# A change to a kernel

A Trainium2 kernel in Tile for eight cores. Each change is traced through the code before it is run; then its result is given, and at the end why.

## The inputs

From the reference program:

~~~python
D_MODEL = 1024
BATCH = 1
SEQ = 512
DEPTH = 1
DEC_BATCH = 1
DEC_SEQ = 512
PAST_LEN = 128
MIX_WIDTH = D_MODEL
MLA_WIDTH = MIX_WIDTH // 2
POOL_WIDTH = MIX_WIDTH - MLA_WIDTH
N_HEADS = 8
QK_NOPE_DIM = 64
QK_ROPE_DIM = 32
QK_HEAD_DIM = QK_NOPE_DIM + QK_ROPE_DIM
V_HEAD_DIM = MLA_WIDTH // N_HEADS
Q_LORA_RANK = D_MODEL // 4
KV_LORA_RANK = D_MODEL // 8
ROPE_THETA = 10000.0
Q_BLOCK = 128
POOL_WINDOWS = (2, 4, 8, 16)
N_POOL_GROUPS = len(POOL_WINDOWS)
POOL_GROUP_DIM = POOL_WIDTH // N_POOL_GROUPS
IN_WIDTH = Q_LORA_RANK + KV_LORA_RANK + QK_ROPE_DIM + POOL_WIDTH
D_FF = 2816
CONV_WIDTH = 3
PLE_DIM = 256
EPS = 1e-6
kernel_name = 'hybrid_mla_pool_encoder'
_drawn_inputs = setup_float32
def setup_float32(seed: int = 0) -> dict:
    key = jax.random.key(0)
    ks = jax.random.split(key, 24)
    f32 = jnp.float32
    def nrm(k, shape, fan_in):
        return jax.random.normal(k, shape, f32) * (fan_in ** -0.5)
    def gain(k, shape):
        return 1.0 + 0.05 * jax.random.normal(k, shape, f32)
    L = DEPTH
    return {
        'x_prompt': jax.random.normal(ks[0], (BATCH, SEQ, D_MODEL), f32),
        'x_sample': jax.random.normal(ks[1], (DEC_BATCH, DEC_SEQ, D_MODEL), f32),
        'p_prompt': jax.random.normal(ks[2], (DEPTH, BATCH, SEQ, PLE_DIM), f32),
        'p_sample': jax.random.normal(ks[3], (DEPTH, DEC_BATCH, DEC_SEQ, PLE_DIM), f32),
        'norm1': gain(ks[4], (L, D_MODEL)),
        'w_in': nrm(ks[5], (L, D_MODEL, IN_WIDTH), D_MODEL),
        'q_a_norm': gain(ks[6], (L, Q_LORA_RANK)),
        'w_q_b': nrm(ks[7], (L, Q_LORA_RANK, N_HEADS, QK_HEAD_DIM), Q_LORA_RANK),
        'kv_a_norm': gain(ks[8], (L, KV_LORA_RANK)),
        'w_kv_b': nrm(ks[9], (L, KV_LORA_RANK, N_HEADS, QK_NOPE_DIM + V_HEAD_DIM), KV_LORA_RANK),
        'pool_w': nrm(ks[10], (L, N_POOL_GROUPS, POOL_GROUP_DIM, POOL_GROUP_DIM), POOL_GROUP_DIM),
        'pool_scale': gain(ks[11], (L, POOL_WIDTH)),
        'w_out': nrm(ks[12], (L, MIX_WIDTH, D_MODEL), MIX_WIDTH),
        'norm2': gain(ks[13], (L, D_MODEL)),
        'w_up': nrm(ks[14], (L, D_MODEL, 2 * D_FF), D_MODEL),
        'conv_w': nrm(ks[15], (L, CONV_WIDTH, 2 * D_FF), CONV_WIDTH),
        'conv_b': 0.02 * jax.random.normal(ks[16], (L, 2 * D_FF), f32),
        'w_down': nrm(ks[17], (L, D_FF, D_MODEL), D_FF),
        'norm3': gain(ks[18], (L, D_MODEL)),
        'w_ple_gate': nrm(ks[19], (L, D_MODEL, D_MODEL), D_MODEL),
        'b_ple_gate': 0.02 * jax.random.normal(ks[20], (L, D_MODEL), f32),
        'w_ple_proj': nrm(ks[21], (L, PLE_DIM, D_MODEL), PLE_DIM),
        'final_norm': gain(ks[22], (D_MODEL,)),
    }
def setup_float32(seed=0):
    import zlib
    import numpy as np
    out = dict(_drawn_inputs(seed))
    spreads = {}
    factors = {'q_a_norm': 8.0,
     'kv_a_norm': 8.0,
     'conv_b': 18.047,
     'norm3': 200.0,
     'b_ple_gate': 200.0,
     'pool_scale': 8.0,
     'norm2': 6.879,
     'p_prompt': 2.794,
     'p_sample': 2.796,
     'w_ple_gate': 3.976,
     'w_ple_proj': 2.785}
    for name, (base, spread) in spreads.items():
        noise = np.random.default_rng([zlib.crc32(name.encode()), seed]).standard_normal(out[name].shape)
        drawn = base * np.exp(spread * noise) if base else spread * noise
        out[name] = __import__('jax').numpy.asarray(drawn.astype(out[name].dtype))
    for name, factor in factors.items():
        out[name] = (out[name] * factor).astype(out[name].dtype)
    return out
def setup_inputs():
    return {k: jnp.asarray(v).astype(jnp.bfloat16) for k, v in setup_float32(0).items()}
~~~

## The kernel

This version passes the check below. Parts that the changes do not touch are left out, as marked.

~~~python
import numpy as np
import ml_dtypes
from concourse import bass, mybir, libnrt
BF = mybir.dt.bfloat16
F32 = mybir.dt.float32
E = mybir.EngineType
ACT = mybir.ActivationFunctionType
OP = mybir.AluOpType
AX = mybir.AxisListType
EPS = 1e-6
NT = 128
D = 1024
FT = 11
WINDOWS = (2, 4, 8, 16)
def input_shard_spec():
    r4 = ("core_b", "hbm")
    return {
        "x_prompt": (None, r4, None),
        "x_sample": (None, r4, None),
        "p_prompt": (None, None, r4, None),
        "p_sample": (None, None, r4, None),
        "w_down": (None, "hbm", None),
    }
# ... lines 24 to 43 left out
def _rope_table():
    inv = 1.0 / (10000.0 ** (np.arange(0, 32, 2, dtype=np.float32) / 32))
    ang = np.arange(512, dtype=np.float32)[:, None] * inv[None, :]
    cos = np.cos(np.concatenate([ang, ang], -1))
    sin = np.sin(np.concatenate([-ang, ang], -1))
    return np.concatenate([cos, sin], -1).reshape(4, 128, 64).astype(np.float32)
def _masks():
    m = np.zeros((4, 128, 34), np.float32)
    for r in range(4):
        c, half = r & 1, r >> 1
        for i, v in enumerate((half == 1 and c == 0, half == 0 and c == 1, half == 1 and c == 1, half == 0 and c == 0)):
            m[r, :, 2 + 8 * i:10 + 8 * i] = v
        m[r, :, 0] = c == 1
        m[r, :, 1] = c == 0
    return m
def _peers(arm):
    rank = int(arm.logical) % 8
    base = int(arm.logical) - rank
    me = libnrt.logical_to_physical_core_id(int(arm.logical))
    out = []
    for q in range(8):
        ph = libnrt.logical_to_physical_core_id(base + q)
        out.append((ph % 8, arm.pa.rid, libnrt.get_dma_mask_from_physical(me, ph)))
    return rank, out
def kernel(tc, ins, outs):
# ... lines 69 to 75 left out
    d_sm = nc.inline_tensor(np.tile(np.eye(64, dtype=np.float32), (2, 2)), "t_sm")
    d_id = nc.inline_tensor(np.eye(128, dtype=np.float32).astype(bf), "t_id")
    order = {E.PE, E.Activation, E.DVE, E.Pool, E.SP}
    with tc.sbuf_pool(name="sb", bufs=1) as sb, tc.sbuf_pool(name="wk", bufs=3) as wk, \
            tc.psum_pool(name="ps", bufs=8) as pp:
        def S(shape, dt, name, tag=None):
            return sb.tile(list(shape), dt, name=name, tag=tag or name)
        def PS():
            return pp.tile([128, 512], F32, tag="ps", name="ps")
        def PT():
            return pp.tile([128, 1024], BF, tag="ps", name="pt")
        def dep(i, on, why):
            tc.add_manual_dep(i.ins, on.ins.name, mybir.DependencyInfo(
                mybir.DependencyClass.Sync, mybir.DependencyReason.DATA), reason=why)
        def after(i, on):
            dep(i, on, "predicated load of the same tile")
        flight = []
        def bulk(out, in_, depth=4, **kw):
            d = nc.sync.dma_start(out=out, in_=in_, **kw)
            if len(flight) >= depth:
                dep(d, flight[-depth], "bounded number of bulk loads in flight")
            flight.append(d)
            return d
# ... lines 99 to 104 left out
        def win(eng, k):
            eng.dma_start(out=w_in[:, k:k + 2, 0:416], in_=wi[:, k:k + 2, 0:416])
        def vload(t, o, nm, n):
            nc.gpsimd.dma_start(out=t[o:o + n, :], in_=ins[nm][0].rearrange("(k p) -> k p", p=128))
        pid = nc.sync.partition_id()
        x = S([128, D], BF, "x")
        xd = nc.sync.dma_start(out=x[:], in_=ins["x_prompt"][0], cond=pid < 4)
        xd2 = nc.sync.dma_start(out=x[:], in_=ins["x_sample"][0], cond=pid >= 4)
        tc.declare_no_dep(xd2.ins, xd.ins, reason="exactly one of the two loads runs on a core")
        sched = tc.manual_schedule(engines=order)
        sched.__enter__()
# ... lines 116 to 120 left out
        nc.scalar.preload_act_table_set("natural_log_exp_and_others")
        win(nc.sync, 2)
        win(nc.sync, 4)
        win(nc.sync, 6)
        vload(vec2, 0, "norm2", 8)
        vload(vec2, 8, "norm3", 8)
        vload(vec2, 16, "pool_scale", 4)
        rr = pid % 4
        w_kv = S([128, 8, 128], BF, "w_kv")
        w_q = S([128, 2, 8, 96], BF, "w_q")
        rope = S([128, 64], F32, "rope")
        bulk(rope[:], d_rope[bass.ds(rr, 1), :, :].rearrange("a p f -> (a p) f"))
        bulk(w_kv[:], ins["w_kv_b"][0])
        bulk(w_q[:], ins["w_q_b"][0].rearrange("(k p) h d -> p k h d", p=128))
        for k in range(0, 8, 2):
            bulk(w_in[:, k:k + 2, 416:928], wi[:, k:k + 2, 416:928])
        tA = S([128, 4, 128], BF, "tA")
        g_a = bulk(tA[:], d_a[bass.ds(rr, 1), :, :].rearrange("a p (g q) -> (a p) g q", g=4))
        tAh = S([16, 4, 128], BF, "tAh")
        bulk(tAh[:], d_ah[bass.ds(rr, 1), :, :].rearrange("a p (g q) -> (a p) g q", g=4))
        pool_w = S([128, 4, 128], BF, "pool_w")
        bulk(pool_w[:], ins["pool_w"][0].rearrange("g c d -> c g d"))
        cc_ = (pid % 2) * (FT * 128)
        msk = S([128, 34], F32, "msk")
        bulk(msk[:], d_mask[bass.ds(rr, 1), :, :].rearrange("a p f -> (a p) f"))
        cvr = S([4, 2, FT * 128], BF, "cvr", "tcv")
        bulk(cvr[0:3], ins["conv_w"][0].rearrange("a (h f) -> a h f", h=2)[:, :, bass.ds(cc_, FT * 128)])
        bulk(cvr[3:4], ins["conv_b"][0:1].rearrange("a (h f) -> a h f", h=2)[:, :, bass.ds(cc_, FT * 128)])
        w_out = S([128, 8, D], BF, "w_out", "tw16")
        wo = ins["w_out"][0].rearrange("(k p) n -> p k n", p=128)
        for k in (4, 5, 6, 7, 0, 1, 2, 3):
            bulk(w_out[:, k, :], wo[:, k, :])
        w_up = [[S([128, 8, 256 if i < 5 else 128], BF, f"w_up{h}{i}") for i in range(6)] for h in range(2)]
        wu = ins["w_up"][0].rearrange("(k p) n -> p k n", p=128)
        for i in range(6):
            n = 256 if i < 5 else 128
            for k in ((0, 4), (4, 8)) if i < 5 else ((0, 8),):
                for h in range(2):
                    g_d = bulk(w_up[h][i][:, k[0]:k[1]], wu[:, k[0]:k[1], bass.ds(cc_ + h * 2816 + i * 256, n)])
                    if (i, k[0], h) == (4, 0, 0):
                        g_u = g_d
        w_dn = [S([128, 7, D], BF, "w_dn0", "twin"), S([128, 4, D], BF, "w_dn1")]
        wd = ins["w_down"][0].rearrange("(k p) n -> p k n", p=128)
        for k in range(FT):
            bulk(w_dn[k // 7][:, k % 7, :], wd[:, k, :])
        pin = S([128, 256], BF, "pin")
        pd = bulk(pin[:], ins["p_prompt"][0, 0], cond=pid < 4)
        w_pp = S([128, 2, D], BF, "w_pp")
        bulk(w_pp[:], ins["w_ple_proj"][0].rearrange("(k p) n -> p k n", p=128))
        pd2 = bulk(pin[:], ins["p_sample"][0, 0], cond=pid >= 4)
        tc.declare_no_dep(pd2.ins, pd.ins, reason="exactly one of the two loads runs on a core")
        bL = S([128, 512], BF, "bL")
        fnL = S([128, 512], BF, "fnL")
        for c in range(2):
            bulk(bL[64 * c:64 * c + 64], ins["b_ple_gate"][0, c * 512:(c + 1) * 512].partition_broadcast(64))
            bulk(fnL[64 * c:64 * c + 64], ins["final_norm"][c * 512:(c + 1) * 512].partition_broadcast(64))
        sm = S([128, 128], F32, "sm")
        bulk(sm[:], d_sm[:, :])
        w_pg = S([128, 8, D], BF, "w_pg", "tw16")
        wg = ins["w_ple_gate"][0].rearrange("(k p) n -> p k n", p=128)
        for k in range(8):
            bulk(w_pg[:, k, :], wg[:, k, :])
        ones = S([128, 128], BF, "ones")
        nc.vector.memset(ones[:], 1.0)
        wrm = S([128, 512], BF, "wrm")
        nc.vector.memset(wrm[:], 0.0)
        epsb = S([128, 1], F32, "epsb")
        nc.vector.memset(epsb[:], EPS)
        mhalf = S([128, 1], F32, "mhalf")
        nc.gpsimd.memset(mhalf[:], -0.5)
        qrbd = S([128, 8, 128], BF, "qrbd")
        nc.gpsimd.memset(qrbd[:], 0.0)
        kT = S([128, 4, 3, 128], BF, "kT")
        uh = S([16, 512], BF, "uh")
        hh = S([128, 2, 8, 130], BF, "hh")
        nc.gpsimd.memset(hh[:, 0], 0.0)
        hbuf = S([128, 8], BF, "hbuf")
        rpart = [S([128, 512], BF, f"rpart{i}") for i in range(2)]
        fin = [S([128, 8, 512], BF, f"fin{i}") for i in range(2)]
        ss = S([128, 4], F32, "ss")
        rstd = S([128, 4], F32, "rstd")
        mse = S([128, 4], F32, "mse")
        junk = S([128, D], BF, "junk")
        with tc.collective(replica_groups=[list(range(8))],
                           shared_outs=[kT[:], uh[:], hh[:], hbuf[:], rpart[0][:], rpart[1][:], fin[0][:], fin[1][:]], sems=8) as cc:
            s_kv, s_uh, s_hh, s_hb = cc.sems[:4]
            s_rp, s_fin = cc.sems[4:6], cc.sems[6:8]
            def send(pr, q, dst, src, sem, mask=None):
                pnc, rid, m = pr[q]
                m = m if mask is None else mask
                cc.remote_dma(dst, src, remote_sem=sem, pid=pnc, routing_id=rid, dma_engine_mask=m)
            def arms():
                for arm in tc.SwitchCoreId([E.Pool], n=128):
                    R, pr = _peers(arm)
                    yield R, R % 4, R // 4 * 4, pr
            def tr(out, in_, id_=None):
                return nc.tensor.transpose(out, in_, ident[:] if id_ is None else id_)
            gv = S([128, 31], F32, "gv")
            warm = PS()
            def warmup(n):
                for _ in range(n):
                    nc.tensor.matmul(warm[:], wrm[:, 0:128], wrm[:], start=True, stop=True)
            warmup(7)
            G1, GQ, GKV, G2, G3, GP = 0, 8, 10, 11, 19, 27
            def G(i):
                return gv[:, i:i + 1]
            xth = S([128, 8, 128], BF, "xth", "txth")
            xtl = S([128, 8, 128], BF, "xtl", "txtl")
            gps = PT()
            tr(gps[:, 0:8], vec1[:, :], ident[0:8, 0:8])
            nc.vector.tensor_copy(gv[:, 0:8], gps[:, 0:8])
            xtp = [PT() for _ in range(4)]
            for k in range(8):
                after(tr(xtp[k // 2][:, (k % 2) * 128:(k % 2) * 128 + 128], x[:, k * 128:(k + 1) * 128]), xd)
            ckp = PS()
            cqp = [PS(), PS()]
            for b in range(4):
                for k in (2 * b, 2 * b + 1):
                    v = xtp[b][:, (k % 2) * 128:(k % 2) * 128 + 128]
                    nc.scalar.activation(xth[:, k, :], v, ACT.Copy, scale=G(G1 + k))
                for k in (2 * b, 2 * b + 1):
                    v = xtp[b][:, (k % 2) * 128:(k % 2) * 128 + 128]
                    nc.vector.scalar_tensor_tensor(xtl[:, k, :], v, G(G1 + k), xth[:, k, :], OP.mult, OP.subtract)
                for part, xt in ((0, xth), (1, xtl)):
                    for k in (2 * b, 2 * b + 1):
                        st, sp = (k == 0 and part == 0), (k == 7 and part == 1)
                        nc.tensor.matmul(ckp[:, 0:128], w_in[:, k, 256:384], xt[:, k, :], start=st, stop=sp)
                        if b < 3:
                            for t in range(2):
                                nc.tensor.matmul(cqp[t][:, 0:128], w_in[:, k, t * 128:(t + 1) * 128], xt[:, k, :], start=st, stop=False)
            after(nc.scalar.activation(junk[:], x[:], ACT.Square, accum_out=ss[:, 0:1]), xd)
            w_kk = S([128, 8, 64], BF, "w_kk")
            nc.gpsimd.tensor_copy(w_kk[:], w_kv[:, :, 0:64])
            w_qn = S([128, 2, 8, 64], BF, "w_qn")
            e1 = S([128, 1], F32, "e1")
            ebc = S([128, 128], BF, "ebc")
            nc.gpsimd.tensor_copy(w_qn[:], w_q[:, :, :, 0:64])
            nc.vector.tensor_scalar(e1[:], ss[:, 0:1], EPS / D, EPS * EPS, OP.mult, OP.add)
            nc.vector.tensor_scalar(ebc[:], ones[:], e1[:], None, OP.mult)
            def rsq(i, n=D):
                nc.scalar.activation(mse[:, i:i + 1], ss[:, i:i + 1], ACT.Ln, bias=epsb[:], scale=1.0 / n)
                nc.scalar.activation(rstd[:, i:i + 1], mse[:, i:i + 1], ACT.Exp, scale=-0.5)
            sqk = S([128, 128], BF, "sqk")
            nc.scalar.activation(sqk[:], ckp[:, 0:128], ACT.Square, scale=float(128 ** -0.5))
# ... lines 265 to 323 left out
            def vmm(sl):
                vp = PS()
                nc.tensor.matmul(vp[:], kT[:, sl, 0, :], w_kv[:, :, 64:128], start=True, stop=True)
                return vp
# ... lines 328 to 346 left out
            def umm(ks):
                for k in ks:
                    nc.tensor.matmul(up_[:, :], xth[:, k, :], w_in[:, k, 416:928], start=k == 0, stop=k == 7)
# ... lines 350 to 380 left out
            for R, r, b4, pr in arms():
                send(pr, b4 + (r + 1) % 4, uh[0:8, :], u[120:128, :], s_uh)
                send(pr, b4 + (r + 3) % 4, uh[8:16, :], u[0:8, :], s_uh)
            cc.wait_inc(s_kv, 48, acquire=[kT[:]])
            nmx = S([128, 8], F32, "nmx")
            nbs = S([128, 8], F32, "nbs")
            rsum = S([128, 8], F32, "rsum")
            P, PTs, tps = {}, {}, {}
            def smm(h):
                sp = PS()
                for n, (a, b) in enumerate(((qa[:, 0, h % 2, h // 2], 0), (qa[:, 0, h % 2, h // 2], 1), (qa[:, 1, h % 2, h // 2], 0), (qrbd[:, h], 2))):
                    nc.tensor.matmul(sp[:], a, kT[:, :, b, :], start=n == 0, stop=n == 3)
                return sp
            def smax(h, sp):
                nc.vector.tensor_reduce(nmx[:, h:h + 1], sp[:], AX.X, OP.max, negate=True)
                nc.vector.tensor_tensor(nbs[:, h:h + 1], nmx[:, h:h + 1], scq, OP.mult)
                P[h] = wk.tile([128, 512], BF, tag="P", name="P")
                nc.scalar.activation(P[h][:], sp[:], ACT.Exp, bias=nbs[:, h:h + 1], scale=scq, accum_out=rsum[:, h:h + 1])
            def ptr(h):
                tps[h] = PT()
                for c in range(4):
                    tr(tps[h][:, c * 128:(c + 1) * 128], P[h][:, c * 128:(c + 1) * 128])
            def pev(h):
                PTs[h] = wk.tile([128, 512], BF, tag="PTs", name="PTs")
                (nc.scalar.copy if h % 2 else nc.vector.tensor_copy)(PTs[h][:], tps[h][:, 0:512])
            def pv(h):
                for c in range(4):
                    nc.tensor.matmul(o_ps[:, h * 64:(h + 1) * 64], PTs[h][:, c * 128:(c + 1) * 128], v_all[:, c, h * 64:(h + 1) * 64], start=c == 0, stop=c == 3)
# ... lines 409 to 412 left out
            def onorm(h0, n):
                sl = slice(h0 * 64, (h0 + n) * 64)
                nc.vector.reciprocal(rinv[:, h0:h0 + n], rsum[:, h0:h0 + n])
                nc.vector.tensor_tensor(o_sb[:, sl].rearrange("p (h d) -> p h d", h=n), o_ps[:, sl].rearrange("p (h d) -> p h d", h=n),
                                        rinv[:, h0:h0 + n].unsqueeze(2).to_broadcast([128, n, 64]), OP.mult)
            def otr(c0, n, eng):
                op = PT()
                for c in range(n):
                    tr(op[:, c * 128:c * 128 + 128], o_sb[:, (c0 + c) * 128:(c0 + c + 1) * 128])
                eng(mixT[:, c0:c0 + n, :], op[:, 0:n * 128].rearrange("p (a b) -> p a b", a=n))
            def xomm(ks, n, st=False, sp=False):
                for k in ks:
                    nc.tensor.matmul(xo[n][:], mixT[:, k, :], w_out[:, k, n * 512:(n + 1) * 512], start=st and k == ks[0], stop=sp and k == ks[-1])
            for h in range(8 + 2):
# ... lines 427 to 429 left out
                if h < 3:
                    (nc.scalar.copy, nc.vector.tensor_copy)[h % 2](v_all[:, h + 1, :], vmm(h + 1)[:])
                if h == 2:
                    o_ps = PS()
                if h == 7:
                    xo += [PS(), PS()]
                    xomm((4, 5, 6, 7), n=0, st=True)
                if h >= 2:
                    ptr(h - 2)
# ... lines 439 to 441 left out
                if h == 3:
                    gps2 = PT()
                    tr(gps2[:, 0:20], vec2[:, :], ident[0:20, 0:20])
                    nc.vector.tensor_copy(gv[:, 11:31], gps2[:, 0:20])
                if h == 4:
                    cc.wait_inc(s_uh, 32, acquire=[uh[:]])
                    mixT = S([128, 8, 128], BF, "mixT")
                    dfp = PS()
                    for g in range(4):
                        nc.tensor.matmul(dfp[:, g * 128:(g + 1) * 128], u[:, g * 128:(g + 1) * 128], tA[:, g, :], start=True, stop=False)
                        nc.tensor.matmul(dfp[:, g * 128:(g + 1) * 128], uh[:, g * 128:(g + 1) * 128], tAh[:, g, :], start=False, stop=True)
                    dif = S([128, 4, 128], BF, "dif")
                    nc.scalar.copy(dif[:], dfp[:].rearrange("p (a b) -> p a b", a=4))
                if h == 6:
                    mxp = PS()
                    for g in range(4):
                        nc.tensor.matmul(mxp[:, g * 128:(g + 1) * 128], pool_w[:, g, :], dif[:, g, :], start=True, stop=True)
                    nc.vector.tensor_tensor(mixT[:, 4:8, :], mxp[:].rearrange("p (a b) -> p a b", a=4),
                                            gv[:, GP:GP + 4].unsqueeze(2).to_broadcast([128, 4, 128]), OP.mult)
                if h == 8:
                    onorm(0, 4)
            xomm((4, 5, 6, 7), n=1, st=True)
            onorm(4, 2)
            otr(0, 2, nc.vector.tensor_copy)
            pv(6)
            pv(7)
            otr(2, 1, nc.scalar.copy)
            onorm(6, 2)
            for n in range(2):
                xomm((0, 1), n=n)
            otr(3, 1, nc.scalar.copy)
            for n in range(2):
                xomm((2,), n=n)
            x2b = S([128, D], BF, "x2b")
            x2 = S([128, D], F32, "x2")
            ssh = S([128, 4], F32, "ssh")
            for n in range(2):
                sl = slice(n * 512, (n + 1) * 512)
                for k in (3,):
                    nc.tensor.matmul(xo[n][:], mixT[:, k, :], w_out[:, k, sl], start=False, stop=k == 3)
                nc.vector.tensor_tensor(x2b[:, sl], xo[n][:], x[:, sl], OP.add)
                nc.scalar.activation(junk[:, sl], x2b[:, sl], ACT.Square, accum_out=ssh[:, n:n + 1])
            ep2 = S([128, 1], F32, "ep2")
            nc.vector.tensor_scalar(ep2[:], ssh[:, 0:1], 1.0 / D, EPS, OP.mult, OP.add)
            nc.scalar.activation(mse[:, 1:2], ssh[:, 1:2], ACT.Ln, bias=ep2[:], scale=1.0 / D)
            nc.scalar.activation(rstd[:, 1:2], mse[:, 1:2], ACT.Exp, scale=-0.5)
            dg = S([128, 2, 128], BF, "dg")
            nc.vector.tensor_scalar(dg[:, 0], ident[:], rstd[:, 1:2], None, OP.mult)
            nc.vector.scalar_tensor_tensor(dg[:, 1], ident[:], rstd[:, 1:2], dg[:, 0], OP.mult, OP.subtract)
            nc.scalar.preload_act_table_set("silu_and_others")
            warmup(5)
            htp = [PS(), PS(), PS(), PS()]
            for k in (0, 2, 1, 3, 4, 6, 5, 7):
                for hl in range(2):
                    nc.tensor.matmul(htp[k % 2 + 2 * (k // 4)][:, (k // 2 % 2) * 128:(k // 2 % 2) * 128 + 128], x2b[:, k * 128:(k + 1) * 128], dg[:, hl], start=hl == 0, stop=hl == 1)
            for k in range(4):
                nc.vector.tensor_scalar(hh[:, 0, 2 * k, 1:129], htp[2 * (k // 2)][:, (k % 2) * 128:(k % 2) * 128 + 128], G(G2 + 2 * k), None, OP.mult)
                nc.scalar.activation(hh[:, 0, 2 * k + 1, 1:129], htp[2 * (k // 2) + 1][:, (k % 2) * 128:(k % 2) * 128 + 128], ACT.Copy, scale=G(G2 + 2 * k + 1))
            hs = S([128, 2, 8], BF, "hs")
            nc.vector.tensor_copy(hs[:, 0], hh[:, 0, :, 1])
            hs_done = nc.vector.tensor_copy(hs[:, 1], hh[:, 0, :, 128])
            for R, r, b4, pr in arms():
                send(pr, R ^ 1, hh[:, 1], hh[:, 0], s_hh)
                if r == 1:
                    for q in (2, 3):
                        send(pr, b4 + q, hbuf[:], hs[:, 1], s_hb)
                elif r == 2:
                    for q in (0, 1):
                        send(pr, b4 + q, hbuf[:], hs[:, 0], s_hb)
            cwT = S([128, 2, FT, 4], F32, "cwT")
            cwp = PT()
            for h in range(2):
                for i in range(FT):
                    o = (h * FT + i) * 4
                    tr(cwp[:, o:o + 4], cvr[:, h, i * 128:(i + 1) * 128], ident[0:4, 0:4])
            nc.vector.tensor_copy(cwT[:].rearrange("p h i c -> p (h i c)"), cwp[:, 0:2 * FT * 4])
            for n in range(2):
                x2_done = nc.vector.tensor_tensor(x2[:, n * 512:(n + 1) * 512], xo[n][:], x[:, n * 512:(n + 1) * 512], OP.add)
            dep(g_u, x2_done, "leave the DMA queues free for the token exchange")
            def wup(h, i, k):
                return w_up[h][i // 2][:, k, (i % 2) * 128:(i % 2) * 128 + 128]
            hp = S([128, 2, 512], F32, "hp", "tva")
            x2L = S([128, 2, 512], F32, "x2L")
            early = {}
            for h, i in ((0, 0), (1, 0), (0, 1)):
                ps = PS()
                for k in range(8):
                    nc.tensor.matmul(ps[:, 1:129], wup(h, i, k), hh[:, 0, k, 1:129], start=k == 0, stop=k == 7)
                early[h, i] = ps
            cc.wait_inc(s_hb, 16, acquire=[hbuf[:]])
            cc.wait_inc(s_hh, 16, acquire=[hh[:]])
            t1 = S([128, 4, 8], F32, "t1")
            nc.vector.tensor_tensor(t1[:], hbuf[:].unsqueeze(1).to_broadcast([128, 4, 8]), msk[:, 2:34].rearrange("p (a b) -> p a b", a=4), OP.mult)
            for i, (dst, other, m_o) in enumerate((
                    (hh[:, 0, :, 0], hh[:, 1, :, 128], 0),
                    (hh[:, 0, :, 129], hh[:, 1, :, 1], 1),
                    (hh[:, 1, :, 0], hs[:, 1], 1),
                    (hh[:, 1, :, 129], hs[:, 0], 0))):
                nc.vector.scalar_tensor_tensor(dst, other, msk[:, m_o:m_o + 1], t1[:, i], OP.mult, OP.add)
            act = S([128, FT, 2, 128], BF, "act", "tcv")
            def upmm(h, i):
                ps = early.pop((h, i), None)
                if ps is not None:
                    for k in range(8):
                        nc.tensor.matmul(ps[:, 130:260], wup(h, i, k), hh[:, 1, k, :], start=k == 0, stop=k == 7)
                    for k in range(8):
                        nc.tensor.matmul(ps[:, 0:130:129], wup(h, i, k), hh[:, 0, k, 0:130:129], start=k == 0, stop=k == 7)
                    return ps[:, 0:260].rearrange("p (s f) -> p s f", s=2)
                ps = PS()
                pv3 = ps[:, 0:260].rearrange("p (s f) -> p s f", s=2)
                for k in range(8):
                    nc.tensor.matmul(pv3, wup(h, i, k), hh[:, :, k, :], start=k == 0, stop=k == 7)
                return pv3
            def conv(h, i, pv3):
                acc = wk.tile([128, 2, 128], F32, tag="acc", name="acc")
                nc.scalar.activation(acc[:], pv3[:, :, 1:129], ACT.Identity, bias=cwT[:, h, i, 3:4], scale=cwT[:, h, i, 1:2])
                acc2 = wk.tile([128, 2, 128], F32, tag="acc2", name="acc2")
                nc.vector.scalar_tensor_tensor(acc2[:], pv3[:, :, 0:128], cwT[:, h, i, 0:1], acc[:], OP.mult, OP.add)
                acc3 = wk.tile([128, 2, 128], F32, tag=f"acc3{h}", name="acc3")
                nc.vector.scalar_tensor_tensor(acc3[:], pv3[:, :, 2:130], cwT[:, h, i, 2:3], acc2[:], OP.mult, OP.add)
                return acc3
            pend = []
            def fin_tile(i, ga, va):
                sg = wk.tile([128, 2, 128], BF, tag="sg", name="sg")
                nc.scalar.activation(sg[:], ga[:], ACT.Silu)
                nc.gpsimd.tensor_tensor(act[:, i], sg[:], va[:], OP.mult)
            for i in range(FT):
                if i == 9:
                    ptp = PT()
                    for k in range(2):
                        after(tr(ptp[:, k * 128:(k + 1) * 128], pin[:, k * 128:(k + 1) * 128]), pd)
                    pT = S([128, 2, 128], BF, "pT")
                    nc.scalar.copy(pT[:], ptp[:, 0:256].rearrange("p (a b) -> p a b", a=2))
                if i == 10:
                    def hproj():
                        for X in range(2):
                            ps = PS()
                            for k in range(2):
                                for c in range(2):
                                    nc.tensor.matmul(ps[64 * c:64 * c + 64, :], pT[:, k, 64 * X:64 * X + 64], w_pp[:, k, c * 512:(c + 1) * 512], start=k == 0, stop=k == 1)
                            nc.scalar.activation(hp[:, X, :], ps[:], ACT.Copy, scale=0.5)
                    hproj()
                if 1 <= i <= 4:
                    X, c = (i - 1) // 2, (i - 1) % 2
                    nc.gpsimd.tensor_copy(x2L[64 * c:64 * c + 64, X, :], x2[64 * X:64 * X + 64, c * 512:(c + 1) * 512])
                ga = conv(0, i, upmm(0, i))
                if pend:
                    fin_tile(*pend.pop())
                va = conv(1, i, upmm(1, i))
                pend.append((i, ga, va))
            fin_tile(*pend.pop())
            def dmm(ps, slot, X, ks):
                for i in ks:
                    for c in range(2):
                        nc.tensor.matmul(ps[64 * c:64 * c + 64, :], act[:, i, slot, 64 * X:64 * X + 64], w_dn[i // 7][:, i % 7, c * 512:(c + 1) * 512], start=i == 0, stop=i == FT - 1)
            spart = S([128, 2, 512], BF, "spart")
            for X in range(2):
                ps = PS()
                dmm(ps, 1, X, range(FT))
                (nc.vector.tensor_copy if X else nc.scalar.copy)(spart[:, X], ps[:])
                for R, r, b4, pr in arms():
                    send(pr, R ^ 1, rpart[X][:], spart[:, X], s_rp[X])
            for X in range(2):
                cc.wait_inc(s_rp[X], 16, acquire=[rpart[X][:]])
                nc.gpsimd.tensor_tensor(x2L[:, X], x2L[:, X], rpart[X][:], OP.add)
            x3b = S([128, 2, 512], BF, "x3b")
            q3 = S([128, 2, 512], F32, "q3", "tqa")
            n3 = S([128, 2, 4, 2, 64], BF, "n3", "txth")
            ob = S([128, 2, 512], BF, "ob", "txtl")
            y = S([128, 2, 512], F32, "y")
            sq3 = S([128, 4], F32, "sq3")
            ms3 = S([128, 4], F32, "ms3")
            rs3 = S([128, 4], F32, "rs3")
            def resid(X, ps):
                nc.vector.tensor_tensor(x3b[:, X], ps[:], x2L[:, X], OP.add)
                nc.scalar.activation(junk[:, 0:512], x3b[:, X], ACT.Square, accum_out=sq3[:, X:X + 1])
            def psum_mm(i):
                rp = PS()
                nc.tensor.matmul(rp[:, 0:1], sm[:], sq3[:, i:i + 1], start=True, stop=True)
                return rp
            def psum_pow(i, rp):
                nc.vector.tensor_scalar(ms3[:, i:i + 1], rp[:, 0:1], 1.0 / D, EPS, OP.mult, OP.add)
                nc.gpsimd.tensor_tensor(rs3[:, i:i + 1], ms3[:, i:i + 1], mhalf[:], OP.pow)
            def n3tr(X):
                gp = PT()
                for j in range(4):
                    tr(gp[:, j * 128:(j + 1) * 128], x3b[:, X, j * 128:(j + 1) * 128])
                nc.vector.tensor_tensor(n3[:, X], gp[:, 0:512].rearrange("p (j c t) -> p j c t", j=4, c=2),
                                        gv[:, G3:G3 + 8].rearrange("p (c j) -> p j c", c=2).unsqueeze(3).to_broadcast([128, 4, 2, 64]), OP.mult)
            def gmm(X, zp, ks):
                for k in ks:
                    for c in range(2):
                        nc.tensor.matmul(zp[64 * c:64 * c + 64, :], n3[:, X, k % 4, k // 4, :], w_pg[:, k, c * 512:(c + 1) * 512], start=k == 0, stop=k == 7)
            def zt(X, zp):
                nc.vector.scalar_tensor_tensor(y[:, X], zp[:], rs3[:, X:X + 1], bL[:], OP.mult, OP.add)
                nc.scalar.activation(y[:, X], y[:, X], ACT.Tanh, scale=0.5)
            def yy(X):
                nc.vector.tensor_tensor(y[:, X], y[:, X], hp[:, X], OP.mult)
                nc.vector.tensor_tensor(y[:, X], y[:, X], q3[:, X], OP.add)
                nc.scalar.activation(junk[:, 0:512], y[:, X], ACT.Square, accum_out=sq3[:, 2 + X:3 + X])
            def finish(X):
                nc.vector.scalar_tensor_tensor(ob[:, X], y[:, X], rs3[:, 2 + X:3 + X], fnL[:], OP.mult, OP.mult)
                for R, r, b4, pr in arms():
                    send(pr, 0, fin[X][:, R, :], ob[:, X], s_fin[X])
            dA, dB = PS(), PS()
            dmm(dA, 0, 0, range(FT))
            resid(0, dA)
            nc.gpsimd.tensor_tensor(q3[:, 0], x3b[:, 0], hp[:, 0], OP.add)
            dmm(dB, 0, 1, range(5))
            n3tr(0)
            dmm(dB, 0, 1, range(5, FT))
            r0 = psum_mm(0)
            zA, zB = PS(), PS()
            gmm(0, zA, range(4))
            psum_pow(0, r0)
            resid(1, dB)
            n3tr(1)
            nc.gpsimd.tensor_tensor(q3[:, 1], x3b[:, 1], hp[:, 1], OP.add)
            gmm(0, zA, range(4, 8))
            r1 = psum_mm(1)
            zt(0, zA)
            gmm(1, zB, range(8))
            psum_pow(1, r1)
            yy(0)
            zt(1, zB)
            r2 = psum_mm(2)
            nc.vector.tensor_tensor(y[:, 1], y[:, 1], hp[:, 1], OP.mult)
            psum_pow(2, r2)
            nc.vector.tensor_tensor(y[:, 1], y[:, 1], q3[:, 1], OP.add)
            nc.scalar.activation(junk[:, 0:512], y[:, 1], ACT.Square, accum_out=sq3[:, 3:4])
            finish(0)
            r3 = psum_mm(3)
            psum_pow(3, r3)
            finish(1)
            for X in range(2):
                for R, r, b4, pr in arms():
                    if R == 0:
                        cc.wait_inc(s_fin[X], 96, acquire=[fin[X][:]])
                for s_ in range(2):
                    for c in range(2):
                        nc.sync.dma_start(out=outs[s_][0].rearrange("(r x t) n -> x t r n", r=4, x=2)[X][:, :, c * 512:(c + 1) * 512],
                                          in_=fin[X][64 * c:64 * c + 64, 4 * s_:4 * s_ + 4, :], cond=pid == 0)
        sched.__exit__(None, None, None)
~~~

## The check

Each version is built for the chip and then run in the instruction-level simulator with its race detector on. The run must end, and the outputs must be finite and agree with the reference within bounds. A version can fail by a data race, a semaphore race, a deadlock, NaN or inf, wrong values, a read of memory that it has not written, or a refusal by the build. The simulator fills memory that was never written with NaN and refuses most reads of bytes that still belong to an earlier tile. Tile gives a tile its slot at its first write; tiles of one tag take their slots in the order in which the code first writes them, while other ready work may be reordered; a deadlock over slots is found when the kernel is built. The race detector takes semaphore waits and drains, with what follows from them, as order. Queue order serves between TensorE's matmuls and transposes, except in the row-tile case below; on another engine it does not order a compute instruction's write after an earlier compute instruction's read, whatever the distance. It also counts as data races, when nothing orders them, two engines on one PSUM bank and 32-partition quadrant, reads included; two matmuls from different row tiles of one tiling mode into one bank and quadrant; and two Pool instructions in which different Q7 cores both read or both write the same 16 partitions, the cores being counted from each operand's start partition. A wait on an engine's compute instruction covers its earlier compute instructions. Most reads of SBUF or PSUM bytes last written under another tensor's name are refused, padding included.

## Change 1, to the kernel above

~~~diff
--- before.py
+++ after.py
@@ -150,6 +150,12 @@
         wo = ins["w_out"][0].rearrange("(k p) n -> p k n", p=128)
         for k in (4, 5, 6, 7, 0, 1, 2, 3):
             bulk(w_out[:, k, :], wo[:, k, :])
+        pin = S([128, 256], BF, "pin")
+        pd = bulk(pin[:], ins["p_prompt"][0, 0], cond=pid < 4)
+        w_pp = S([128, 2, D], BF, "w_pp")
+        bulk(w_pp[:], ins["w_ple_proj"][0].rearrange("(k p) n -> p k n", p=128))
+        pd2 = bulk(pin[:], ins["p_sample"][0, 0], cond=pid >= 4)
+        tc.declare_no_dep(pd2.ins, pd.ins, reason="exactly one of the two loads runs on a core")
         w_up = [[S([128, 8, 256 if i < 5 else 128], BF, f"w_up{h}{i}") for i in range(6)] for h in range(2)]
         wu = ins["w_up"][0].rearrange("(k p) n -> p k n", p=128)
         for i in range(6):
@@ -163,16 +169,10 @@
         wd = ins["w_down"][0].rearrange("(k p) n -> p k n", p=128)
         for k in range(FT):
             bulk(w_dn[k // 7][:, k % 7, :], wd[:, k, :])
-        pin = S([128, 256], BF, "pin")
-        pd = bulk(pin[:], ins["p_prompt"][0, 0], cond=pid < 4)
-        w_pp = S([128, 2, D], BF, "w_pp")
-        bulk(w_pp[:], ins["w_ple_proj"][0].rearrange("(k p) n -> p k n", p=128))
-        pd2 = bulk(pin[:], ins["p_sample"][0, 0], cond=pid >= 4)
-        tc.declare_no_dep(pd2.ins, pd.ins, reason="exactly one of the two loads runs on a core")
-        bL = S([128, 512], BF, "bL")
+        bR = S([1, D], BF, "bR")
+        bulk(bR[:], ins["b_ple_gate"][0:1])
         fnL = S([128, 512], BF, "fnL")
         for c in range(2):
-            bulk(bL[64 * c:64 * c + 64], ins["b_ple_gate"][0, c * 512:(c + 1) * 512].partition_broadcast(64))
             bulk(fnL[64 * c:64 * c + 64], ins["final_norm"][c * 512:(c + 1) * 512].partition_broadcast(64))
         sm = S([128, 128], F32, "sm")
         bulk(sm[:], d_sm[:, :])
@@ -188,6 +188,8 @@
         nc.vector.memset(epsb[:], EPS)
         mhalf = S([128, 1], F32, "mhalf")
         nc.gpsimd.memset(mhalf[:], -0.5)
+        half = S([1, 1], F32, "half")
+        nc.gpsimd.memset(half[:], 0.5)
         qrbd = S([128, 8, 128], BF, "qrbd")
         nc.gpsimd.memset(qrbd[:], 0.0)
         kT = S([128, 4, 3, 128], BF, "kT")
@@ -197,20 +199,25 @@
         hbuf = S([128, 8], BF, "hbuf")
         rpart = [S([128, 512], BF, f"rpart{i}") for i in range(2)]
         fin = [S([128, 8, 512], BF, f"fin{i}") for i in range(2)]
+        frs = S([128, 2, 8], F32, "frs")
         ss = S([128, 4], F32, "ss")
         rstd = S([128, 4], F32, "rstd")
         mse = S([128, 4], F32, "mse")
         junk = S([128, D], BF, "junk")
         with tc.collective(replica_groups=[list(range(8))],
-                           shared_outs=[kT[:], uh[:], hh[:], hbuf[:], rpart[0][:], rpart[1][:], fin[0][:], fin[1][:]], sems=8) as cc:
+                           shared_outs=[kT[:], uh[:], hh[:], hbuf[:], rpart[0][:], rpart[1][:], fin[0][:], fin[1][:], frs[:]], sems=12) as cc:
             s_kv, s_uh, s_hh, s_hb = cc.sems[:4]
-            s_rp, s_fin = cc.sems[4:6], cc.sems[6:8]
+            s_rp, s_near, s_far, s_rs = cc.sems[4:6], cc.sems[6:8], cc.sems[8:10], cc.sems[10:12]
             def send(pr, q, dst, src, sem, mask=None):
                 pnc, rid, m = pr[q]
                 m = m if mask is None else mask
                 cc.remote_dma(dst, src, remote_sem=sem, pid=pnc, routing_id=rid, dma_engine_mask=m)
             def arms():
                 for arm in tc.SwitchCoreId([E.Pool], n=128):
+                    R, pr = _peers(arm)
+                    yield R, R % 4, R // 4 * 4, pr
+            def arms2():
+                for arm in tc.SwitchCoreId([E.Pool, E.DVE], n=128):
                     R, pr = _peers(arm)
                     yield R, R % 4, R // 4 * 4, pr
             def tr(out, in_, id_=None):
@@ -466,10 +473,15 @@
             pv(6)
             pv(7)
             otr(2, 1, nc.scalar.copy)
+            ptp = PT()
+            for k in range(2):
+                after(tr(ptp[:, k * 128:(k + 1) * 128], pin[:, k * 128:(k + 1) * 128]), pd)
+            pT = S([128, 2, 128], BF, "pT")
             onorm(6, 2)
             for n in range(2):
                 xomm((0, 1), n=n)
             otr(3, 1, nc.scalar.copy)
+            nc.scalar.copy(pT[:], ptp[:, 0:256].rearrange("p (a b) -> p a b", a=2))
             for n in range(2):
                 xomm((2,), n=n)
             x2b = S([128, D], BF, "x2b")
@@ -489,7 +501,12 @@
             nc.vector.tensor_scalar(dg[:, 0], ident[:], rstd[:, 1:2], None, OP.mult)
             nc.vector.scalar_tensor_tensor(dg[:, 1], ident[:], rstd[:, 1:2], dg[:, 0], OP.mult, OP.subtract)
             nc.scalar.preload_act_table_set("silu_and_others")
-            warmup(5)
+            hps = [PS(), PS()]
+            for X in range(2):
+                for k in range(2):
+                    for c in range(2):
+                        nc.tensor.matmul(hps[X][64 * c:64 * c + 64, :], pT[:, k, 64 * X:64 * X + 64], w_pp[:, k, c * 512:(c + 1) * 512], start=k == 0, stop=k == 1)
+            warmup(2)
             htp = [PS(), PS(), PS(), PS()]
             for k in (0, 2, 1, 3, 4, 6, 5, 7):
                 for hl in range(2):
@@ -497,6 +514,9 @@
             for k in range(4):
                 nc.vector.tensor_scalar(hh[:, 0, 2 * k, 1:129], htp[2 * (k // 2)][:, (k % 2) * 128:(k % 2) * 128 + 128], G(G2 + 2 * k), None, OP.mult)
                 nc.scalar.activation(hh[:, 0, 2 * k + 1, 1:129], htp[2 * (k // 2) + 1][:, (k % 2) * 128:(k % 2) * 128 + 128], ACT.Copy, scale=G(G2 + 2 * k + 1))
+            hp = S([128, 2, 512], BF, "hp")
+            for X in range(2):
+                nc.scalar.activation(hp[:, X, :], hps[X][:], ACT.Copy, scale=0.5)
             hs = S([128, 2, 8], BF, "hs")
             nc.vector.tensor_copy(hs[:, 0], hh[:, 0, :, 1])
             hs_done = nc.vector.tensor_copy(hs[:, 1], hh[:, 0, :, 128])
@@ -520,8 +540,7 @@
             dep(g_u, x2_done, "leave the DMA queues free for the token exchange")
             def wup(h, i, k):
                 return w_up[h][i // 2][:, k, (i % 2) * 128:(i % 2) * 128 + 128]
-            hp = S([128, 2, 512], F32, "hp", "tva")
-            x2L = S([128, 2, 512], F32, "x2L")
+            x2L = S([128, 2, 512], F32, "x2L", "tva")
             early = {}
             for h, i in ((0, 0), (1, 0), (0, 1)):
                 ps = PS()
@@ -566,21 +585,6 @@
                 nc.scalar.activation(sg[:], ga[:], ACT.Silu)
                 nc.gpsimd.tensor_tensor(act[:, i], sg[:], va[:], OP.mult)
             for i in range(FT):
-                if i == 9:
-                    ptp = PT()
-                    for k in range(2):
-                        after(tr(ptp[:, k * 128:(k + 1) * 128], pin[:, k * 128:(k + 1) * 128]), pd)
-                    pT = S([128, 2, 128], BF, "pT")
-                    nc.scalar.copy(pT[:], ptp[:, 0:256].rearrange("p (a b) -> p a b", a=2))
-                if i == 10:
-                    def hproj():
-                        for X in range(2):
-                            ps = PS()
-                            for k in range(2):
-                                for c in range(2):
-                                    nc.tensor.matmul(ps[64 * c:64 * c + 64, :], pT[:, k, 64 * X:64 * X + 64], w_pp[:, k, c * 512:(c + 1) * 512], start=k == 0, stop=k == 1)
-                            nc.scalar.activation(hp[:, X, :], ps[:], ACT.Copy, scale=0.5)
-                    hproj()
                 if 1 <= i <= 4:
                     X, c = (i - 1) // 2, (i - 1) % 2
                     nc.gpsimd.tensor_copy(x2L[64 * c:64 * c + 64, X, :], x2[64 * X:64 * X + 64, c * 512:(c + 1) * 512])
@@ -605,10 +609,12 @@
                 cc.wait_inc(s_rp[X], 16, acquire=[rpart[X][:]])
                 nc.gpsimd.tensor_tensor(x2L[:, X], x2L[:, X], rpart[X][:], OP.add)
             x3b = S([128, 2, 512], BF, "x3b")
-            q3 = S([128, 2, 512], F32, "q3", "tqa")
+            q3 = S([128, 2, 512], BF, "q3")
             n3 = S([128, 2, 4, 2, 64], BF, "n3", "txth")
             ob = S([128, 2, 512], BF, "ob", "txtl")
-            y = S([128, 2, 512], F32, "y")
+            y = S([128, 2, 512], BF, "y")
+            msr = S([1, 2, 64], F32, "msr")
+            sdr = S([1, 2, 64], BF, "sdr")
             sq3 = S([128, 4], F32, "sq3")
             ms3 = S([128, 4], F32, "ms3")
             rs3 = S([128, 4], F32, "rs3")
@@ -618,8 +624,13 @@
             def psum_mm(i):
                 rp = PS()
                 nc.tensor.matmul(rp[:, 0:1], sm[:], sq3[:, i:i + 1], start=True, stop=True)
+                if i < 2:
+                    nc.tensor.matmul(rp[0:1, 64:128], sq3[:, i:i + 1], sm[:, 0:64], start=True, stop=True)
                 return rp
             def psum_pow(i, rp):
+                if i < 2:
+                    nc.vector.tensor_scalar(msr[:, i], rp[0:1, 64:128], 1.0 / D, EPS, OP.mult, OP.add)
+                    nc.gpsimd.tensor_tensor(sdr[:, i], msr[:, i], half[:].to_broadcast([1, 64]), OP.pow)
                 nc.vector.tensor_scalar(ms3[:, i:i + 1], rp[:, 0:1], 1.0 / D, EPS, OP.mult, OP.add)
                 nc.gpsimd.tensor_tensor(rs3[:, i:i + 1], ms3[:, i:i + 1], mhalf[:], OP.pow)
             def n3tr(X):
@@ -631,18 +642,22 @@
             def gmm(X, zp, ks):
                 for k in ks:
                     for c in range(2):
-                        nc.tensor.matmul(zp[64 * c:64 * c + 64, :], n3[:, X, k % 4, k // 4, :], w_pg[:, k, c * 512:(c + 1) * 512], start=k == 0, stop=k == 7)
-            def zt(X, zp):
-                nc.vector.scalar_tensor_tensor(y[:, X], zp[:], rs3[:, X:X + 1], bL[:], OP.mult, OP.add)
-                nc.scalar.activation(y[:, X], y[:, X], ACT.Tanh, scale=0.5)
+                        nc.tensor.matmul(zp[64 * c:64 * c + 64, :], n3[:, X, k % 4, k // 4, :], w_pg[:, k, c * 512:(c + 1) * 512], start=k == 0, stop=False)
+            def gate(X, zp):
+                for c in range(2):
+                    nc.tensor.matmul(zp[64 * c:64 * c + 64, :], sdr[:, X], bR[:, c * 512:(c + 1) * 512], start=False, stop=True)
+                nc.scalar.activation(y[:, X], zp[:], ACT.Tanh, scale=hrs[:, X:X + 1])
             def yy(X):
                 nc.vector.tensor_tensor(y[:, X], y[:, X], hp[:, X], OP.mult)
                 nc.vector.tensor_tensor(y[:, X], y[:, X], q3[:, X], OP.add)
+                nc.vector.tensor_tensor(ob[:, X], y[:, X], fnL[:], OP.mult)
                 nc.scalar.activation(junk[:, 0:512], y[:, X], ACT.Square, accum_out=sq3[:, 2 + X:3 + X])
-            def finish(X):
-                nc.vector.scalar_tensor_tensor(ob[:, X], y[:, X], rs3[:, 2 + X:3 + X], fnL[:], OP.mult, OP.mult)
                 for R, r, b4, pr in arms():
-                    send(pr, 0, fin[X][:, R, :], ob[:, X], s_fin[X])
+                    send(pr, 0, fin[X][:, R, :], ob[:, X], (s_near if r < 2 else s_far)[X])
+            def fin_rs(X):
+                psum_pow(2 + X, psum_mm(2 + X))
+                for R, r, b4, pr in arms():
+                    send(pr, 0, frs[:, X, R:R + 1], rs3[:, 2 + X:3 + X], s_rs[X])
             dA, dB = PS(), PS()
             dmm(dA, 0, 0, range(FT))
             resid(0, dA)
@@ -654,31 +669,34 @@
             zA, zB = PS(), PS()
             gmm(0, zA, range(4))
             psum_pow(0, r0)
+            hrs = S([128, 2], F32, "hrs")
             resid(1, dB)
             n3tr(1)
+            nc.vector.tensor_scalar(hrs[:, 0:1], rs3[:, 0:1], 0.5, None, OP.mult)
+            gmm(0, zA, range(4, 8))
+            gate(0, zA)
+            r1 = psum_mm(1)
+            psum_pow(1, r1)
             nc.gpsimd.tensor_tensor(q3[:, 1], x3b[:, 1], hp[:, 1], OP.add)
-            gmm(0, zA, range(4, 8))
-            r1 = psum_mm(1)
-            zt(0, zA)
             gmm(1, zB, range(8))
-            psum_pow(1, r1)
             yy(0)
-            zt(1, zB)
-            r2 = psum_mm(2)
-            nc.vector.tensor_tensor(y[:, 1], y[:, 1], hp[:, 1], OP.mult)
-            psum_pow(2, r2)
-            nc.vector.tensor_tensor(y[:, 1], y[:, 1], q3[:, 1], OP.add)
-            nc.scalar.activation(junk[:, 0:512], y[:, 1], ACT.Square, accum_out=sq3[:, 3:4])
-            finish(0)
-            r3 = psum_mm(3)
-            psum_pow(3, r3)
-            finish(1)
+            nc.vector.tensor_scalar(hrs[:, 1:2], rs3[:, 1:2], 0.5, None, OP.mult)
+            gate(1, zB)
+            fin_rs(0)
+            yy(1)
+            fin_rs(1)
             for X in range(2):
-                for R, r, b4, pr in arms():
+                for R, r, b4, pr in arms2():
                     if R == 0:
-                        cc.wait_inc(s_fin[X], 96, acquire=[fin[X][:]])
-                for s_ in range(2):
-                    for c in range(2):
-                        nc.sync.dma_start(out=outs[s_][0].rearrange("(r x t) n -> x t r n", r=4, x=2)[X][:, :, c * 512:(c + 1) * 512],
-                                          in_=fin[X][64 * c:64 * c + 64, 4 * s_:4 * s_ + 4, :], cond=pid == 0)
+                        cc.wait_inc(s_rs[X], 96, acquire=[frs[:, X]])
+                        for far in range(2):
+                            cc.wait_inc((s_near, s_far)[far][X], (64, 32)[far], acquire=[fin[X][:, 4 * s_ + 2 * far:4 * s_ + 2 * far + 2] for s_ in range(2)])
+                            for s_ in range(2):
+                                for q in range(4 * s_ + 2 * far, 4 * s_ + 2 * far + 2):
+                                    nc.vector.tensor_scalar(fin[X][:, q], fin[X][:, q], frs[:, X, q:q + 1], None, OP.mult)
+                for far in range(2):
+                    for s_ in range(2):
+                        for c in range(2):
+                            nc.sync.dma_start(out=outs[s_][0].rearrange("(r x t) n -> x t r n", r=4, x=2)[X][:, 2 * far:2 * far + 2, c * 512:(c + 1) * 512],
+                                              in_=fin[X][64 * c:64 * c + 64, 4 * s_ + 2 * far:4 * s_ + 2 * far + 2, :], cond=pid == 0)
         sched.__exit__(None, None, None)
~~~

### Trace

1. The hunks, in order.
- Loads: `pin`, `w_pp` and `pd2` move ahead of the `w_up` loads. `bL` becomes `bR` [1, 1024].
- Constants: `half` [1,1] is new.
- Collective: `frs` [128,2,8] F32 joins `shared_outs`; sems go from 8 to 12; `s_near`, `s_far`, `s_rs` replace `s_fin`; `arms2` adds DVE.
- Attention tail: `ptp`, `pT` and `hps` (two PSUM tiles) move there; `warmup(5)` becomes `warmup(2)`; `hp` becomes BF under its own tag; `x2L` takes tag "tva".
- FFN loop: its pin/hproj blocks go.
- Tail: `q3` and `y` are BF; `msr`, `sdr`, `hrs` are new; the bias enters by matmul; the final scale moves to core 0.

2. Does the load order block anything? `dep(g_u, x2_done, ...)` holds SP at the w_up load (4,0,0) until x2 is done, and all bulk loads sit on `nc.sync`. The `hps` matmuls precede the `htp` matmuls on PE, so `pin` and `w_pp` have to load before `g_u`. The diff puts them before every w_up load, hence ahead of it. The depth rule refers to `flight[-4]`, always an earlier load. No cycle. The transposes carry `after(..., pd)` explicitly, and `pd2`, the later write of `pin`, is tracked as usual.

3. PSUM slots (8 under "ps"). `warm` lives until `warmup(2)`. At the `hps` writes the tiles still live are `warm`, `xo[0]`, `xo[1]`, `hps[0]`, `hps[1]`: five. `o_ps` is last read by `onorm(6, 2)`, and `ptp` by the pT copy, both issued earlier. `htp[0..2]` bring eight. The ninth request, the last `htp`, needs `warm`'s slot. `warmup(2)` stands before `htp` in PE order, so that slot is released without waiting on `htp`. Next comes `cwp`: it waits for an `htp` or `hps` reader, which are the hh evacuations and `nc.scalar.activation(hp[:, X, :], hps[X][:], ...)`. None of these needs `cwp`. No deadlock.

4. Is `pT` written in time? The ACT order is otr(2) copy, otr(3) copy, pT copy. The otr(3) copy waits for `onorm(6, 2)`, which needs pv(7), already issued on PE. The `hps` matmuls follow on PE and wait for ACT. The two halves `hps[X][64*c:64*c+64]` are different quadrants, and each opens its group with `start=k == 0`. The PSUM page of the Trainium skill says the zero region is the bank times the quadrants written, so one half cannot clear the other.

5. Tag "tva" now holds `x2L` (4 KiB, as the F32 `hp` did). Its first write is the Pool copy at i=1, long after pv(7), the last printed reader of `v_all`. The declaration of `v_all` is left out, so that it is the other tile of the tag cannot be confirmed. The four copies at i=1..4 cover (X,c) = (0,0),(0,1),(1,0),(1,1), the whole tile, before the `rpart` add.
SBUF: bR−bL +1024, hp +2048, x2L −4096, q3 +2048, y −2048, and msr, sdr, frs, half, hrs about +900. The net is slightly negative.

6. The row statistic. `rp[0:1, 64:128]` = sq3[:, i]ᵀ · sm[:, 0:64]. `sm` is eye(64) tiled 2×2, so element j is sq3[j] + sq3[64+j], the sum of squares of token j. Shapes: K=128, M=1, N=64, fp32 both sides. Its `start=True` clears bits in quadrant 0, but the finished `rp[:, 0:1]` keeps its data, since only bits are cleared. DVE reads `rp` into `msr`, which is SBUF, and Pool raises it to 0.5 into `sdr`; no Pool operand is in PSUM. `half` is written by memset at the start. All start at partition 0, so Q7 core 0 handles both.

7. Does the bias arrive with the right scale? zp + sqrt(ms)·b, then Tanh with scale 0.5·rstd, gives tanh(0.5(rstd·z + b)), the old expression. `gate` uses K=1, M=64, N=512: `sdr[:, X]` [1,64] against `bR[:, c*512:(c+1)*512]`. It has `start=False` after gmm's k=7, and the bits were set by k=0, so it accumulates. Is this a row-tile conflict? The stated race is two row tiles of one tiling mode. K=128 spans all rows and K=1 sits at row 0, so these are not two row tiles of one mode, and queue order serves.
The bf16 rounding of `sdr` is about 0.2% to 0.4% of b (spread near 4), against gate arguments in the hundreds from norm3 ×200. That is harmless.

8. Tail order. ACT: the resid(1) Square precedes Tanh 0. DVE: msr0, ms3_0, resid(1), n3tr(1), then hrs0, which waits for Pool's rs3_0. PE: gmm(0) ends, gate(0) waits for sdr0, which Pool wrote from earlier DVE work. psum_mm(2) follows gate(1) and needs the yy(0) Square, which comes after Tanh 0. No cycle. The columns `hrs[:, 0:1]` and `[:, 1:2]` are each written before their gate.
`q3[:, 1]` is written on Pool before `yy(1)`. `ob` = y·fnL and fin·frs restores y·rstd·fn. The extra bf16 roundings are a few times 2⁻⁹.

9. Semaphore counts. Eight ranks send to core 0. At 16 each that would be 128, yet the passing code waits 96 on `s_fin`. Does the new split agree? `s_rs` has the same eight senders and the same 96. `s_near` takes R=0,1,4,5 and `s_far` R=2,3,6,7, waited at 64 and 32, in total 96 again. Which sender supplies less than 16 rests on the mask from `get_dma_mask_from_physical`, not printed. The `s_hb` wait of 16 shows 2→0 giving 16, and `s_uh` shows 1→0 and 3→0 giving 16, so the shortfall is not spread plainly. The split's total fits the passing constant; a different division (48/48) would hang the near wait. This stays a risk.

10. Core 0's rescale. The near acquire covers `fin[X][:, 4*s_:4*s_+2]`, ranks 0,1,4,5, matching `r < 2`; the far acquire covers 4*s_+2..3. DVE scales exactly those q by `frs[:, X, q:q+1]`, acquired first. Inside `arms2` DVE follows the acquire as a tracked write of the tile. The output DMAs read after the DVE writes, and on other cores `cond=pid == 0` skips them. Rank indices 2*far within each group of four match the output slice `2*far:2*far+2`. Sources `ob[:, X]` and `rs3[:, 2+X]` are not rewritten after their sends.

11. Weighing. The placement, slots, arithmetic and order all close. The open point is the 64/32 split, which agrees in sum with the passing 96. Should it be wrong, the near wait hangs or the far data races. The riskiest new access is the in-place scaling of `fin`, closed by the acquires on `s_rs`, `s_near` and `s_far`. The forecast is a pass, with a hang the likeliest failure.

Verdict before the run: it passes the check (chance of passing: 71 in 100).

### Result

The version deadlocked.

~~~text
concourse.bass_interp.DeadlockException: Deadlock detected!
 Core 0 deadlocked waiting for Sem107 (collective_6_88), sem=48 is_ge 64 in instruction I-10938
 Core 0 deadlocked waiting for Sem97 (barrier_Pool_Activation_PE_DVE_SP_release), sem=0 is_ge 1 in instruction I-7597
~~~

## Trying a fix

Step 9 named this risk: `collective_6` is `cc.sems[6]`, `s_near[0]`, holding 48 where 64 is required. The proven total of 96 leaves 48 for `s_far`; likely, same-group senders add 16 each and cross-group senders 8. Both waits must be 48; the tuple also serves X=1.

~~~diff
--- before.py
+++ after.py
@@ -691,5 +691,5 @@
                         cc.wait_inc(s_rs[X], 96, acquire=[frs[:, X]])
                         for far in range(2):
-                            cc.wait_inc((s_near, s_far)[far][X], (64, 32)[far], acquire=[fin[X][:, 4 * s_ + 2 * far:4 * s_ + 2 * far + 2] for s_ in range(2)])
+                            cc.wait_inc((s_near, s_far)[far][X], 48, acquire=[fin[X][:, 4 * s_ + 2 * far:4 * s_ + 2 * far + 2] for s_ in range(2)])
                             for s_ in range(2):
                                 for q in range(4 * s_ + 2 * far, 4 * s_ + 2 * far + 2):
~~~

Near ranks 0, 1, 4, 5 supply the observed 48, and far ranks 2, 3, 6, 7 the remaining 48 of 96, so each wait covers all its senders. `s_rs` keeps eight senders and 96. No space is added. The far share is inferred rather than observed, and the first hang may have hidden a fault in the rescale or the final values; both risks look small. Chance of passing: 85 in 100.

The patched version passed the check.

The patched version passed; it was not run on a chip. The pass bears out 48 on both slots, for both X, and shows no second fault behind the hang. It does not show how each 48 divides among the senders: 16 for rank 0 and 8 for the cross-group senders stay a guess about masks that are not printed. The one changed line cures the fault and gives up nothing, since near and far ranks are still awaited apart.

## Why change 1 failed

A settled fact about `cc.wait_inc` as called here decides the case: it only declares a count, and later accesses of the acquired buffers wait for it. So the `tensor_scalar` on `fin[X]` waits for whatever number is declared, and nobody but ranks 0, 1, 4 and 5 increments that slot.

The passing kernel had one slot per X and waited for the total, so the division among senders did not matter there.

A chip would hang as well if its masks are these: an unsatisfiable semaphore wait is a cause of hangs that the Trainium skill names in "Debugging Trainium Hangs".

The trace in hindsight. Step 9 went wrong. It wrote "The split's total fits the passing constant" and accepted agreement of the sum, though it had named the 48/48 division and its hang.

The printed waits of the passing code refute the split. `cc.wait_inc(s_hh, 16, ...)` makes 1→0 worth 16, `cc.wait_inc(s_uh, 32, ...)` then makes 3→0 worth 16, and `cc.wait_inc(s_hb, 16, ...)` makes 2→0 worth 16. Ranks 2 and 3 alone fill the 32 of `s_far`; ranks 6 and 7 also send on it and must add something. Out of 96, `s_near` cannot reach 64. So the printed waits, two of which step 9 itself quoted, already ruled out 64/32, and the missing masks were not needed for that.

Step 11 called the scaling of `fin` "closed by the acquires"; the count announced on `s_near` with one of them was the fault itself. At 48/48 the far wait of 32 is short by 16 as well, but DVE, which scales the near ranks first, never gets to the far ones. That hazard was not reported; the patched version waits for 48 on both.

To carry over. When one semaphore's count is split over several, derive each sender's increment from the other printed waits that it serves, bound the senders that have none by the old total, and sum per new slot; agreement of the total proves nothing about the parts.
